# A change to a kernel

A Trainium2 kernel in raw Bass. Each change is traced through the code before it is run; then its result is given, and at the end why.

## The inputs

From the reference program:

~~~python
D_MODEL = 1024
BATCH = 1
SEQ = 256
DEPTH = 2
ATT_HEADS = 8
ATT_HEAD_DIM = 64
ATT_WIDTH = ATT_HEADS * ATT_HEAD_DIM
MLSTM_HEADS = 4
MLSTM_HEAD_DIM = 128
MLSTM_WIDTH = MLSTM_HEADS * MLSTM_HEAD_DIM
CONV_WIDTH = 4
GMLP_GROUPS = 4
GMLP_GROUP_DIM = 128
GMLP_WIDTH = GMLP_GROUPS * GMLP_GROUP_DIM
CHUNK = 128
D_FF = 2816
FFN_RES = 0.5
N_BRANCH = 3
EPS = 1e-6
SPLITS = (3 * ATT_WIDTH, ATT_HEADS,
          2 * MLSTM_WIDTH, MLSTM_WIDTH, MLSTM_HEADS, MLSTM_HEADS, MLSTM_WIDTH,
          2 * GMLP_WIDTH, N_BRANCH * D_MODEL)
D_IN = 3 * ATT_WIDTH + ATT_HEADS + 3 * MLSTM_WIDTH + 2 * MLSTM_HEADS + MLSTM_WIDTH + 2 * GMLP_WIDTH + N_BRANCH * D_MODEL
kernel_name = 'hybrid_fox_mlstm_gmlp_macaron'
_drawn_inputs = setup_inputs
def setup_inputs(seed: int = 0) -> dict:
    key = jax.random.key(seed)
    ks = jax.random.split(key, 25)
    f32 = jnp.float32
    def nrm(k, shape, scale):
        return jax.random.normal(k, shape, f32) * scale
    def gain(k, shape):
        return 1.0 + 0.02 * jax.random.normal(k, shape, f32)
    out_scale = (2 * DEPTH) ** -0.5
    return {
        'x': nrm(ks[0], (BATCH, SEQ, D_MODEL), 1.0),
        'norm_ffn1': gain(ks[1], (DEPTH, D_MODEL)),
        'ffn1_gate': nrm(ks[2], (DEPTH, D_MODEL, D_FF), D_MODEL ** -0.5),
        'ffn1_up': nrm(ks[3], (DEPTH, D_MODEL, D_FF), D_MODEL ** -0.5),
        'ffn1_down': nrm(ks[4], (DEPTH, D_FF, D_MODEL), D_FF ** -0.5 * out_scale),
        'norm_mix': gain(ks[5], (DEPTH, D_MODEL)),
        'w_in': nrm(ks[6], (DEPTH, D_MODEL, D_IN), D_MODEL ** -0.5),
        'b_f_att': jnp.linspace(1.0, 5.0, ATT_HEADS, dtype=f32)[None, :] + nrm(ks[7], (DEPTH, ATT_HEADS), 0.1),
        'b_i_ml': nrm(ks[8], (DEPTH, MLSTM_HEADS), 0.1),
        'b_f_ml': jnp.linspace(3.0, 6.0, MLSTM_HEADS, dtype=f32)[None, :] + nrm(ks[9], (DEPTH, MLSTM_HEADS), 0.1),
        'conv_ml': nrm(ks[10], (DEPTH, CONV_WIDTH, 2 * MLSTM_WIDTH), CONV_WIDTH ** -0.5),
        'norm_ml_head': gain(ks[11], (DEPTH, MLSTM_WIDTH)),
        'norm_gmlp': gain(ks[12], (DEPTH, GMLP_WIDTH)),
        'w_spatial': nrm(ks[13], (DEPTH, GMLP_GROUPS, CHUNK, CHUNK), CHUNK ** -0.5),
        'b_spatial': 1.0 + nrm(ks[14], (DEPTH, GMLP_GROUPS, CHUNK), 0.1),
        'w_br_att': nrm(ks[15], (DEPTH, ATT_WIDTH, D_MODEL), ATT_WIDTH ** -0.5),
        'w_br_ml': nrm(ks[16], (DEPTH, MLSTM_WIDTH, D_MODEL), MLSTM_WIDTH ** -0.5),
        'w_br_gmlp': nrm(ks[17], (DEPTH, GMLP_WIDTH, D_MODEL), GMLP_WIDTH ** -0.5),
        'w_out': nrm(ks[18], (DEPTH, D_MODEL, D_MODEL), D_MODEL ** -0.5 * out_scale),
        'norm_ffn2': gain(ks[19], (DEPTH, D_MODEL)),
        'ffn2_gate': nrm(ks[20], (DEPTH, D_MODEL, D_FF), D_MODEL ** -0.5),
        'ffn2_up': nrm(ks[21], (DEPTH, D_MODEL, D_FF), D_MODEL ** -0.5),
        'ffn2_down': nrm(ks[22], (DEPTH, D_FF, D_MODEL), D_FF ** -0.5 * out_scale),
        'norm_final': gain(ks[23], (D_MODEL,)),
    }
def setup_inputs(seed=0):
    import zlib
    import numpy as np
    out = dict(_drawn_inputs(seed))
    spreads = {}
    factors = {'norm_ffn1': 8.0,
     'norm_mix': 4.808,
     'b_i_ml': 64.0,
     'norm_ml_head': 64.0,
     'norm_gmlp': 27.357,
     'norm_ffn2': 8.0,
     'norm_final': 8.4,
     'b_spatial': 3.741}
    for name, (base, spread) in spreads.items():
        noise = np.random.default_rng([zlib.crc32(name.encode()), seed]).standard_normal(out[name].shape)
        drawn = base * np.exp(spread * noise) if base else spread * noise
        out[name] = __import__('jax').numpy.asarray(drawn.astype(out[name].dtype))
    for name, factor in factors.items():
        out[name] = (out[name] * factor).astype(out[name].dtype)
    return out
~~~

## The kernel

This version passes the check below. Parts that the changes do not touch are left out, as marked.

~~~python
from contextlib import ExitStack
import concourse.bass as bass
from concourse import mybir
F32 = mybir.dt.float32
F32R = mybir.dt.float32r
BF16 = mybir.dt.bfloat16
ALU = mybir.AluOpType
ACT = mybir.ActivationFunctionType
AX = mybir.AxisListType
P = 128
EPS = 1e-6
NEG = -1e30
RING = 3
LOAD_INC = 96
class Chain:
    def __init__(self, engine, sem, layer, per_layer):
        self.engine, self.sem, self.n, self.per_layer = engine, sem, 0, per_layer
        self.base = layer * per_layer
    def __call__(self, instruction):
        instruction.then_inc(self.sem, 1)
        self.n += 1
        self.engine.wait_ge(self.sem, self.base + self.n)
    def end(self):
        assert self.n == self.per_layer, (self.n, self.per_layer)
def trunk(nc, x, norm_ffn1, ffn1_gate, ffn1_up, ffn1_down, norm_mix, w_in, b_f_att, b_i_ml, b_f_ml,
# ... lines 26 to 28 left out
    S = x.shape[1]
    NT = S // P
    KD = D // P
    AH = b_f_att.shape[1]
    MH = b_i_ml.shape[1]
    AW, MW = w_br_att.shape[1], w_br_ml.shape[1]
    DH = AW // AH
    NTAP = conv_ml.shape[1]
    CB = 512
    WB = 256
    NB = DFF // WB
    NGATE = 3 * D // CB
    MF, MI, AF = 0, 32, 64
    SMALL = AF + AH
    GROUP = 3 * CB + AH
    assert NT == 2 and KD == 8 and AW == MW == CB and AH == 2 * MH and DH == 64 and GROUP == 3 * CB + 2 * MH
    FFN_UNITS = 3 * NB
    U_SMALL = FFN_UNITS
    U_WI = U_SMALL + 2
    U_GATE = U_WI + 18
    U_BR = U_GATE + 2 * NGATE
    U_OUT = U_BR + 6
# ... lines 51 to 53 left out
    ATT_SCALE = DH ** -0.5
    ML_SCALE = float(P) ** -0.5
    TURN_BANKS, MERGED_BANKS = (4, 6), (2, 4)
    PROWS = 2 * MH + NTAP * KD
    with ExitStack() as ctx:
        def sb(name, shape, dt=F32):
            return ctx.enter_context(nc.sbuf_tensor(name, shape, dt))
        def sem(name):
            return ctx.enter_context(nc.semaphore(name))
        ps = ctx.enter_context(nc.psum_tensor("ps", [P, 8, 512], F32))
        xs = sb("xs", [P, NT, D])
        xT_hi = sb("xT_hi", [P, KD, S], F32R)
        xT_lo = sb("xT_lo", [P, KD, S], F32R)
# ... lines 67 to 69 left out
        featT = sb("featT", [P, 6, 4, S])
        tokv = sb("tokv", [P, 3, NT, CB])
        gates = sb("gates", [P, NGATE, NT, CB])
# ... lines 73 to 76 left out
        z_rows = sb("z_rows", [P, S])
# ... lines 78 to 85 left out
        wsT = sb("wsT", [P, 4, P])
        lcol = sb("lcol", [P, PROWS])
        lb = sb("lb", [P, 1])
        ident = sb("ident", [P, P])
        ident16 = sb("ident16", [P, P], BF16)
# ... lines 91 to 97 stand in the diff
        h = gates[:, 0, 1, :].rearrange("p (t n) -> p t n", t=NT)
        hT_hi = [yT_hi[:, 0, i:i + 2, :] for i in (0, 2)]
        hT_lo = [yT_lo[:, 0, i:i + 2, :] for i in (0, 2)]
        xhat = scr[:, 0:2 * D].rearrange("p (t n) -> p t n", t=NT)
# ... lines 102 to 110 left out
        w_intra = scr[:, 1024:2048].rearrange("p (c n) -> p c n", c=2)
# ... lines 112 to 119 left out
        prow = gates[0:PROWS, 2, 0, 0:P]
        squared = gates[:, 3:5].rearrange("p b t n -> p b (t n)")
        ssq, rstd = tiny[:, 0:2], tiny[:, 2:4]
# ... lines 123 to 125 left out
        negmax, rsum = tiny[:, 16:24], tiny[:, 24:32]
        rinv = tiny[:, 32:40]
        n_state = tiny[:, 40:44]
        w_inter = tiny[:, 44:48]
        den, rden = tiny[:, 48:56], tiny[:, 56:64]
# ... lines 131 to 142 stand in the diff
        x_ready, ssq_ready, rstd_ready, xhat_ready = sem("x_ready"), sem("ssq_ready"), sem("rstd_ready"), sem("xhat_ready")
        ones_ready = sem("ones_ready")
        xT_turned, xT_hi_ready, xT_lo_ready = sem("xT_turned"), sem("xT_hi_ready"), sem("xT_lo_ready")
# ... lines 146 to 152 stand in the diff
        gelu_v_done, gelu_u_done, gssq_ready, grstd_ready, vhat_ready = (
            sem("gelu_v_done"), sem("gelu_u_done"), sem("gssq_ready"), sem("grstd_ready"), sem("vhat_ready"))
        z_ready, expz_ready, exp1_ready, lnz_ready, ls_ready = (
            sem("z_ready"), sem("expz_ready"), sem("exp1_ready"), sem("lnz_ready"), sem("ls_ready"))
        spatial_done, gm_gained, gm_y_ready, gm_hi_ready, gm_lo_ready = (
            sem("spatial_done"), sem("gm_gained"), sem("gm_y_ready"), sem("gm_hi_ready"), sem("gm_lo_ready"))
        rows_ready, rexp_ready, conv_ready, mlqk_ready = sem("rows_ready"), sem("rexp_ready"), sem("conv_ready"), sem("mlqk_ready")
        decay_done, rT_done, w_intra_ready, rT_ready = sem("decay_done"), sem("rT_done"), sem("w_intra_ready"), sem("rT_ready")
        kq_done, k_turned, k_tok_ready, qk_ready, v_w_ready = (
            sem("kq_done"), sem("k_turned"), sem("k_tok_ready"), sem("qk_ready"), sem("v_w_ready"))
        state_done, intra_done, c_state_ready, n_state_ready = sem("state_done"), sem("intra_done"), sem("c_state_ready"), sem("n_state_ready")
        inter_done, h_num_ready, hsq_ready, hssq_ready, hrstd_ready, hn_ready = (
            sem("inter_done"), sem("h_num_ready"), sem("hsq_ready"), sem("hssq_ready"), sem("hrstd_ready"), sem("hn_ready"))
        ml_turned, so_ready, ml_y_ready, ml_hi_ready, ml_lo_ready = (
            sem("ml_turned"), sem("so_ready"), sem("ml_y_ready"), sem("ml_hi_ready"), sem("ml_lo_ready"))
# ... lines 168 to 174 stand in the diff
            def at(ap, layer):
                return ap[bass.ds(layer, 1)]
            def load(layer, j, slot, parts, turn=0):
                sp.wait_ge(lo_ready, UNITS * layer + j + RING * turn + 1)
                for dst, src in parts:
                    sp.dma_start(dst, src).then_inc(raw_loaded[slot], LOAD_INC // len(parts))
            def gate_up(layer, j, slot, wg, wu, half, t, turn=0):
                dst = w_raw[:, slot, :].rearrange("p (k n) -> p k n", k=4)
# ... lines 183 to 185 left out
            def down(layer, j, slot, wd, t, turn=0):
                dst = w_raw[:, slot, :].rearrange("p (k n) -> p k n", k=2)
# ... lines 188 to 202 left out
            def w_in_block(layer, j, slot, col, half, turn=0):
                dst = w_raw[:, slot, :].rearrange("p (k n) -> p k n", k=4)
                src = at(w_in, layer).rearrange("o (k p) n -> p (o k) n", p=P)[:, 4 * half:4 * half + 4, bass.ds(col, CB)]
                load(layer, j, slot, [(dst[:, k:k + 2, :], src[:, k:k + 2, :]) for k in (0, 2)], turn)
            def rows256(layer, j, slot, w, r):
                dst = w_raw[:, slot, :].rearrange("p (k n) -> p k n", k=2)
# ... lines 209 to 212 left out
            with sp.Fori(0, DEPTH, 1) as l:
# ... lines 214 to 230 left out
                for half in range(2):
                    j = U_SMALL + half
                    dst = w_raw[:, j % RING, 0:4 * SMALL].rearrange("p (k n) -> p k n", k=4)
# ... lines 234 to 318 left out
        def _(act):
            def split(layer, j, turn=0, width=2048):
                slot = j % RING
                act.wait_ge(raw_loaded[slot], LOAD_INC * (UNITS // RING * layer + j // RING + turn + 1))
                act.wait_ge(unit_done, UNITS * layer + j + RING * turn + 1)
                nc.scalar.copy(w_hi[:, slot, 0:width], w_raw[:, slot, 0:width]).then_inc(hi_ready, 1)
            def pe_has(layer, j, turn=0):
                act.wait_ge(unit_done, UNITS * layer + j + RING * turn + RING + 1)
            def turn_in(group, banks=TURN_BANKS, parts=range(4)):
                for i in parts:
                    t, q = i // 2, i % 2
                    act.wait_ge(xT_turned, 4 * group + i + 1)
                    src = ps[:, banks[t] + q, :].rearrange("p (c n) -> p c n", c=4)
                    nc.scalar.copy(xT_hi[:, 4 * q:4 * q + 4, t * P:(t + 1) * P], src).then_inc(xT_hi_ready, 1)
# ... lines 333 to 337 left out
            def silus(layer, call, b, t):
                act.wait_ge(gu0_done, NB * call + t + 1)
                nc.scalar.activation(silu[:, 0, :], ps[:, 4, 0:WB], ACT.Silu, scale=rstd[:, 0:1]).then_inc(silu_done, 1)
            def silu1():
                nc.scalar.activation(silu[:, 1, :], ps[:, 5, 0:WB], ACT.Silu, scale=rstd[:, 1:2]).then_inc(silu_done, 1)
            def hT(call, t, last=0):
                act.wait_ge(hT_turned, NB * call + t + 1)
                nc.scalar.copy(hT_hi[last], ps[:, 6 + last, :].rearrange("p (k n) -> p k n", k=2)).then_inc(hT_hi_ready, 1)
            def ffn(l, call, b, n, next_width=2048):
                split(l, b + RING)
                act.wait_ge(rstd_ready, 2 * n + 2)
# ... lines 349 to 358 left out
                with act.Fori(1, NB - 1, 1) as t:
                    block(t)
                    split(l, b + 3, t)
                    split(l, b + 4, t)
                block(NB - 1)
# ... lines 364 to 392 stand in the diff
                        if b == 4:
                            act.wait_ge(ml_lo_ready, l + 1)
                        act.wait_ge(gate0_done, NGATE * l + b + 1)
# ... lines 396 to 418 stand in the diff
                    order(nc.scalar.activation(rows, z_rows[0:SMALL, :], ACT.Abs))
                    nc.scalar.activation(rows, rows, ACT.Exp, scale=-1.0).then_inc(expz_ready, 1)
                    act.wait_ge(exp1_ready, l + 1)
                    nc.scalar.activation(rows, rows, ACT.Ln).then_inc(lnz_ready, 1)
                def row_exp():
                    act.wait_ge(rows_ready, l + 1)
                    nc.scalar.activation(r_row[0:MH, :], r_row[0:MH, :], ACT.Exp).then_inc(rexp_ready, 1)
                def ml_silu():
# ... lines 427 to 433 stand in the diff
                    act.wait_ge(decay_done, l + 1)
                    nc.scalar.activation(w_intra, ps[:, 6:8, :], ACT.Exp).then_inc(w_intra_ready, 1)
                def ml_k_tok():
                    act.wait_ge(k_turned, l + 1)
                    nc.scalar.copy(k_tok, ps[:, 1, :]).then_inc(k_tok_ready, 1)
                def ml_state():
                    act.wait_ge(state_done, l + 1)
                    nc.scalar.copy(c_state, ps[:, 1, :]).then_inc(c_state_ready, 1)
                def ml_squares():
                    act.wait_ge(h_num_ready, l + 1)
                    nc.scalar.activation(ml_y, scr[:, 2560:3584], ACT.Square).then_inc(hsq_ready, 1)
                def ml_hi():
                    act.wait_ge(ml_y_ready, l + 1)
                    nc.scalar.copy(yT_hi[:, 1].rearrange("p c t -> p (c t)"), ml_y).then_inc(ml_hi_ready, 1)
                def gm_hi():
                    act.wait_ge(gm_y_ready, l + 1)
                    nc.scalar.copy(yT_hi[:, 2].rearrange("p c t -> p (c t)"), gm_y).then_inc(gm_hi_ready, 1)
                def att_exp(p):
                    act.wait_ge(max_ready, 4 * l + p + 1)
                    for e in range(2):
                        for t in range(2):
                            src = ps[:, 2 + e, 0:256] if t else ps[:, 2 + e, 256:384]
                            dst = prob[:, 512 * e:512 * e + 256] if t else prob[:, 512 * e + 256:512 * e + 384]
                            c = 4 * (p % 2) + 2 * e + t
                            nc.scalar.activation(dst, src, ACT.Exp, bias=negmax[:, c:c + 1],
                                                 accum_out=rsum[:, c:c + 1]).then_inc(prob_ready, 1)
                def att_probT(p):
                    act.wait_ge(p_turned, 4 * l + p + 1)
                    dst = probT.rearrange("p (e n) -> p e n", e=2)[:, :, 0:384]
                    nc.scalar.copy(dst, ps[:, 2:4, 0:384]).then_inc(probT_ready, 1)
                def att_yT():
# ... lines 465 to 480 stand in the diff
                split(l, U_FFN2 - 1 + RING)
                ffn(l, 2 * l + 1, U_FFN2, 3 * l + 2)
                order.end()
            squares(3 * DEPTH)
        @block.vector
        def _(dve):
            dve.sem_inc(lo_ready, RING)
            def split(layer, j, turn=0, width=2048):
                slot = j % RING
                dve.wait_ge(hi_ready, UNITS * layer + j + RING * turn + 1)
                nc.vector.tensor_tensor(w_lo[:, slot, 0:width], w_raw[:, slot, 0:width],
                                        w_hi[:, slot, 0:width].bitcast(F32), ALU.subtract).then_inc(lo_ready, 1)
            def pe_has(layer, j, turn=0):
                dve.wait_ge(unit_done, UNITS * layer + j + RING * turn + RING + 1)
# ... lines 495 to 506 left out
            def gained(t, q):
                sl = slice(512 * q, 512 * q + 512)
                nc.vector.tensor_tensor(xhat[:, t, sl], xs[:, t, sl], gain[:, sl], ALU.mult).then_inc(xhat_ready, 1)
            def normed(n, t, q):
                dve.wait_ge(rstd_ready, 2 * n + t + 1)
                sl = slice(512 * q, 512 * q + 512)
                nc.vector.scalar_tensor_tensor(out=xhat[:, t, sl], in0=xs[:, t, sl], scalar=rstd[:, t:t + 1],
                                               in1=gain[:, sl], op0=ALU.mult, op1=ALU.mult).then_inc(xhat_ready, 1)
            def have_gain(n):
                dve.wait_ge(gain_loaded, 16 * (n + 1))
            def lo_in(group, i, banks=TURN_BANKS):
                t, q = i // 2, i % 2
                dve.wait_ge(xT_hi_ready, 4 * group + i + 1)
                src = ps[:, banks[t] + q, :].rearrange("p (c n) -> p c n", c=4)
                sl = (slice(None), slice(4 * q, 4 * q + 4), slice(t * P, (t + 1) * P))
                nc.vector.tensor_tensor(xT_lo[sl], src, xT_hi[sl].bitcast(F32), ALU.subtract).then_inc(xT_lo_ready, 1)
            def hidden(call, t):
                for i in range(NT):
                    dve.wait_ge(silu_done, 2 * NB * call + 2 * t + i + 1)
                    nc.vector.scalar_tensor_tensor(out=h[:, i, :], in0=ps[:, 4 + i, WB:2 * WB], scalar=rstd[:, i:i + 1],
                                                   in1=silu[:, i, :], op0=ALU.mult, op1=ALU.mult).then_inc(h_ready, 1)
# ... lines 528 to 531 left out
            def ffn(l, call, b, next_width=2048):
# ... lines 533 to 539 left out
                with dve.Fori(1, NB - 1, 1) as t:
                    block(t)
                    split(l, b + 3, t)
                    split(l, b + 4, t)
                block(NB - 1)
                hT(call, NB - 1, 1)
                split(l, b + FFN_UNITS, 0, next_width)
# ... lines 547 to 554 stand in the diff
                have_x(3 * l, 1)
                for t in range(NT):
                    for q in range(2):
                        gained(t, q)
# ... lines 559 to 562 left out
                ffn(l, 2 * l, 0, 4 * SMALL)
                split(l, FFN_UNITS + 1, 0, 4 * SMALL)
                n = 3 * l + 1
                for t in range(NT):
                    for q in range(2):
# ... lines 568 to 584 stand in the diff
                        for c in chunks:
                            if back == 0:
                                ins = nc.vector.tensor_scalar(mlqk[:, c, :], ml_raw[:, c, :], taps[j][:, c:c + 1], None, ALU.mult)
# ... lines 588 to 595 left out
                def gm_scale_v():
                    dve.wait_ge(grstd_ready, l + 1)
                    for t in range(NT):
                        ins = nc.vector.tensor_scalar(gm_v[:, t, :], gm_v[:, t, :], grstd[:, t:t + 1], None, ALU.mult)
# ... lines 600 to 611 stand in the diff
                    nc.vector.scalar_tensor_tensor(out=ls_rows[0:SMALL, :], in0=z_rows[0:SMALL, :], scalar=0.0,
                                                   in1=ls_rows[0:SMALL, :], op0=ALU.min, op1=ALU.subtract).then_inc(ls_ready, 1)
                def row_scans():
# ... lines 615 to 627 left out
                    nc.vector.tensor_scalar(m, m, -1.0, None, ALU.mult).then_inc(rows_ready, 1)
                    order(nc.vector.tensor_tensor_scan(negc[AF:AF + AH, :], ls_rows[AF:AF + AH, :], ls_rows[AF:AF + AH, :], 0.0, ALU.add, ALU.bypass))
                    nc.vector.tensor_scalar(negc[AF:AF + AH, :], negc[AF:AF + AH, :], -1.0, None, ALU.mult).then_inc(negc_ready, 1)
                def gm_mix():
# ... lines 632 to 641 left out
                    nc.vector.tensor_tensor(gm_y, gm_y, gm_u, ALU.mult).then_inc(gm_y_ready, 1)
# ... lines 643 to 647 left out
                def gm_lo():
# ... lines 649 to 651 left out
                def ml_weights():
# ... lines 653 to 661 left out
                def ml_n_state():
                    dve.wait_ge(state_done, l + 1)
                    nc.vector.tensor_copy(n_state, ps[:, 7, 0:MH]).then_inc(n_state_ready, 1)
                def ml_outputs():
# ... lines 666 to 682 left out
                def ml_head_norm():
# ... lines 684 to 688 left out
                def ml_gain():
# ... lines 690 to 696 left out
                def ml_lo():
# ... lines 698 to 700 left out
                def att_max(p):
                    dve.wait_ge(score_done, 4 * l + p + 1)
                    nm = negmax[:, 4 * (p % 2):4 * (p % 2) + 4].rearrange("p (e t) -> p e t", e=2)
                    nc.vector.tensor_reduce(nm[:, :, 1:2], ps[:, 2:4, 0:256], AX.X, ALU.max, negate=True)
                    nc.vector.tensor_reduce(nm[:, :, 0:1], ps[:, 2:4, 256:384], AX.X, ALU.max, negate=True).then_inc(max_ready, 1)
                def att_y(p):
                    c = 4 * (p % 2)
                    dve.wait_ge(prob_ready, 16 * l + 4 * p + 4)
                    order(nc.vector.reciprocal(rinv[:, c:c + 4], rsum[:, c:c + 4]))
                    dve.wait_ge(pv_done, 4 * l + p + 1)
                    for t in range(NT):
                        r = rinv[:, c:c + 4].rearrange("p (e t) -> p e t", e=2)[:, :, t:t + 1].to_broadcast([P, 2, DH])
                        dst = y_tok[:, t, 128 * p:128 * p + 128].rearrange("p (e d) -> p e d", e=2)
                        ins = nc.vector.tensor_tensor(dst, ps[:, 2:4, 384 + DH * t:384 + DH * t + DH], r, ALU.mult)
                    ins.then_inc(y_tok_ready, 1)
# ... lines 716 to 720 left out
                def merge(r, o):
                    t, half = o // 2, o % 2
# ... lines 723 to 727 left out
                    dst = merged[:, t, 512 * half:512 * half + 512]
                    first = dst if r == 0 else mtmp[:, o % 2, :]
                    nc.vector.scalar_tensor_tensor(out=first, in0=g, scalar=1.0, in1=ps[:, 4 + o, :],
                                                   op0=ALU.add, op1=ALU.mult).then_inc(br_evac, 1)
                    if r:
                        dve.wait_ge(br_evac, 12 * l + 4 * r + o + 1)
                        ins = nc.vector.tensor_tensor(dst, dst, mtmp[:, o % 2, :], ALU.add)
                        if r == 2:
                            ins.then_inc(merged_ready, 1)
                        else:
# ... lines 738 to 746 stand in the diff
                        36: [lambda o=o: merge(2, o) for o in range(4)]}
# ... lines 748 to 753 stand in the diff
                    lo_in(4 * l + 2, i, MERGED_BANKS)
                for j in range(U_OUT - 2, U_OUT + 2):
                    split(l, j + RING)
# ... lines 757 to 783 left out
        def _(pe):
            pe.sem_inc(unit_done, RING)
            def mm3(dst, x_hi, x_lo, w_h, w_l, first, last, feature_major=False):
                for i, (a, b) in enumerate(((x_hi, w_h), (x_hi, w_l), (x_lo, w_h))):
                    if feature_major:
                        a, b = b, a
                    ins = nc.tensor.matmul(dst, a, b, start=first and i == 0, stop=last and i == 2, skip_group_check=True)
                return ins
# ... lines 792 to 814 left out
            def have_xT(group, i):
                pe.wait_ge(xT_lo_ready, 4 * group + i + 1)
# ... lines 817 to 864 left out
            with pe.Fori(0, DEPTH, 1) as l:
# ... lines 866 to 869 left out
                def feature_block(j, half, bank, turns):
                    begin(l, j, turns)
                    slot = j % RING
                    for c in range(4):
                        for k in range(4):
                            kk = 4 * half + k
                            wk = slice(512 * k + P * c, 512 * k + P * c + P)
                            ins = mm3(ps[:, bank + c // 2, 256 * (c % 2):256 * (c % 2) + 256], xT_hi[:, kk, :], xT_lo[:, kk, :],
# ... lines 878 to 904 stand in the diff
                    for t in range(NT):
                        for k in range(4):
                            xk = (slice(None), 4 + k, slice(t * P, (t + 1) * P))
                            wk = slice(512 * k, 512 * k + 512)
                            ins = mm3(ps[:, 4 + t, :], xT_hi[xk], xT_lo[xk], w_hi[:, slot, wk], w_lo[:, slot, wk], False, k == 3)
                    ins.then_inc(unit_done, 1)
                mm = nc.tensor.matmul
                def spatial():
                    pe.wait_ge(wsT_ready, l + 1)
# ... lines 914 to 918 left out
                                     wsT[:, g4, :], start=True, stop=True)
                    ins.then_inc(spatial_done, 1)
                def decay():
# ... lines 922 to 928 stand in the diff
                           start=True, stop=False, skip_group_check=True)
                        for hd in range(MH):
                            mm(ps[:, 6 + c, P * hd:P * hd + P], head_sel[:, hd, :], negm[:, P * c:P * c + P],
# ... lines 932 to 951 left out
                def state_intra():
                    pe.wait_ge(k_tok_ready, l + 1)
                    pe.wait_ge(v_w_ready, l + 1)
                    for hd in range(MH):
                        sl = slice(P * hd, P * hd + P)
                        mm(ps[:, 1, sl], k_tok[:, sl], v_w[:, sl], start=True, stop=True)
                        ins = mm(ps[:, 7, hd:hd + 1], k_tok[:, sl], tok16[:, 3, hd:hd + 1], start=True, stop=True)
                    ins.then_inc(state_done, 1)
                    pe.wait_ge(qk_ready, l + 1)
                    for c, bank in ((0, 0), (1, 6)):
# ... lines 962 to 975 stand in the diff
                    ins.then_inc(inter_done, 1)
                def turn_heads():
                    pe.wait_ge(hn_ready, l + 1)
                    for hd in range(MH):
                        for c in range(2):
                            ins = nc.tensor.transpose(ps[:, hd // 2, 256 * (hd % 2) + P * c:256 * (hd % 2) + P * c + P],
                                                      hm[:, c, P * hd:P * hd + P], ident[:, :])
# ... lines 983 to 989 stand in the diff
                    for e in range(2):
                        for t in range(NT):
                            dst = ps[:, 2 + e, 0:256] if t else ps[:, 2 + e, 256:384]
                            keys = P * (t + 1)
                            hp = slice(DH * e, DH * e + DH)
                            mm(dst, qT[hp, p, P * t:P * t + P], kT[hp, p, 0:keys], start=True, stop=False, skip_group_check=True)
                            mm(dst, head_sel[:, 2 * p + e, :], negc[:, 0:keys], start=False, stop=False, skip_group_check=True)
                            ins = mm(dst[:, keys - P:keys], ident16[:, :], mask_q[:, :], start=False, stop=True, skip_group_check=True)
                    ins.then_inc(score_done, 1)
                def turn_p(p):
                    pe.wait_ge(prob_ready, 16 * l + 4 * p + 4)
                    for e in range(2):
                        for i in range(3):
                            ins = nc.tensor.transpose(ps[:, 2 + e, P * i:P * i + P], prob[:, 512 * e + P * i:512 * e + P * i + P], ident[:, :])
                    ins.then_inc(p_turned, 1)
                def pv(p):
                    pe.wait_ge(probT_ready, 4 * l + p + 1)
                    for e in range(2):
                        hd = 2 * p + e
                        v = lambda c: att_v[:, c, DH * hd:DH * hd + DH]
                        pt = lambda i: probT[:, 512 * e + P * i:512 * e + P * i + P]
                        mm(ps[:, 2 + e, 384:384 + DH], pt(2), v(0), start=True, stop=True)
                        mm(ps[:, 2 + e, 384 + DH:512], pt(0), v(0), start=True, stop=False)
                        ins = mm(ps[:, 2 + e, 384 + DH:512], pt(1), v(1), start=False, stop=True)
                    ins.then_inc(pv_done, 1)
                def turn_y():
                    pe.wait_ge(y_tok_ready, 4 * l + 4)
                    for c in range(4):
                        for t in range(NT):
                            ins = nc.tensor.transpose(ps[:, 2 + c // 2, 256 * (c % 2) + P * t:256 * (c % 2) + P * t + P],
# ... lines 1020 to 1027 stand in the diff
                    for half in range(2):
# ... lines 1029 to 1035 stand in the diff
                        for f in work.get(U_GATE + 2 * b + half - U_SMALL, []):
                            f()
                for r, ready in enumerate((gm_lo_ready, ml_lo_ready, att_lo_ready)):
                    pe.wait_ge(ready, l + 1)
                    if r == 0:
                        pe.wait_ge(gate_evac, 12 * (l + 1))
                        pe.wait_ge(ml_y_ready, l + 1)
                    for a in range(2):
                        j = U_BR + 2 * r + a
                        begin(l, j)
                        for o in range(4):
                            t, half = o // 2, o % 2
# ... lines 1048 to 1097 left out
~~~

## The check

Each version is built for the chip and then run in the instruction-level simulator with its race detector on. The run must end, and the outputs must be finite and agree with the reference within bounds. A version can fail by a data race, a semaphore race, a deadlock, NaN or inf, wrong values, a read of memory that it has not written, or a refusal by the build. The simulator fills memory that was never written with NaN and refuses most reads of bytes that still belong to an earlier tile.

## Change 1, to the kernel above

~~~diff
--- before.py
+++ after.py
@@ -91,7 +91,8 @@
         mask_q = sb("mask_q", [P, P], BF16)
         mask_k = sb("mask_k", [P, P], BF16)
         zeros16 = sb("zeros16", [P, 512], BF16)
-        ones = sb("ones", [P, 1])
+        ones = sb("ones", [P, P])
+        rstd_row = sb("rstd_row", [P, S])
         tok16 = sb("tok16", [P, 4, MH])
         tiny = sb("tiny", [P, 96])
         silu = gates[:, 0, 0, :].rearrange("p (t n) -> p t n", t=NT)
@@ -131,12 +132,13 @@
         hssq, hrstd = tiny[:, 64:72], tiny[:, 72:80]
         m_prev = tiny[0:MH, 80:81]
         li_row = r_row[:, S:2 * S]
-        dtmp = tiny[:, 84:88]
+        dtmp, half_rstd = tiny[:, 84:88], tiny[:, 88:90]
+        diag = gates[:, 5, 0, 0:S].rearrange("p (t n) -> p t n", t=NT)
         x_loaded, par_loaded, gain_loaded = sem("x_loaded"), sem("par_loaded"), sem("gain_loaded")
         raw_loaded = [sem(f"raw_loaded{i}") for i in range(RING)]
         bias_cleared = sem("bias_cleared")
         const_ready, masks_ready = sem("const_ready"), sem("masks_ready")
-        par_turned, lcol_ready, wsT_copied, wsT_ready = sem("par_turned"), sem("lcol_ready"), sem("wsT_copied"), sem("wsT_ready")
+        par_turned, wsT_copied, wsT_ready = sem("par_turned"), sem("wsT_copied"), sem("wsT_ready")
         hi_ready = sem("hi_ready")
         lo_ready = sem("lo_ready")
         unit_done = sem("unit_done")
@@ -146,7 +148,8 @@
         acc_done = sem("acc_done")
         gu0_done, silu_done, h_ready = sem("gu0_done"), sem("silu_done"), sem("h_ready")
         hT_turned, hT_hi_ready, hT_lo_ready = sem("hT_turned"), sem("hT_hi_ready"), sem("hT_lo_ready")
-        proj_evac = sem("proj_evac")
+        feat_evac, tok_evac = sem("feat_evac"), sem("tok_evac")
+        diag_ready, rstd_row_done, rstd_row_ready = sem("diag_ready"), sem("rstd_row_done"), sem("rstd_row_ready")
         gate0_done, gate_evac = sem("gate0_done"), sem("gate_evac")
         br_done, br_evac, merged_ready = sem("br_done"), sem("br_evac"), sem("merged_ready")
         dve_chain, act_chain, pool_chain = sem("dve_chain"), sem("act_chain"), sem("pool_chain")
@@ -168,7 +171,7 @@
         score_done, max_ready, prob_ready, p_turned, probT_ready, pv_done, y_tok_ready = (
             sem("score_done"), sem("max_ready"), sem("prob_ready"), sem("p_turned"), sem("probT_ready"), sem("pv_done"), sem("y_tok_ready"))
         y_turned, att_hi_ready, att_lo_ready = sem("y_turned"), sem("att_hi_ready"), sem("att_lo_ready")
-        qk_scaled, negc_ready, out_stored = sem("qk_scaled"), sem("negc_ready"), sem("out_stored")
+        negc_ready, out_stored = sem("negc_ready"), sem("out_stored")
         block = ctx.enter_context(nc.Block())
         @block.sync
         def _(sp):
@@ -364,29 +367,28 @@
                 hT(call, NB - 1, 1)
                 split(l, b + FFN_UNITS, 0, next_width)
                 split(l, b + FFN_UNITS + 1, 0, next_width)
-            act.sem_inc(proj_evac, 3)
+            act.sem_inc(tok_evac, 1)
             for j in range(2):
                 split(0, j)
             with act.Fori(0, DEPTH, 1) as l:
-                order = Chain(act, act_chain, l, 3)
+                order = Chain(act, act_chain, l, 4)
                 squares(3 * l, [0])
                 turn_in(4 * l)
                 squares(3 * l, [1])
                 split(l, 2)
                 ffn(l, 2 * l, 0, 3 * l, 4 * SMALL)
                 squares(3 * l + 1)
-                turn_in(4 * l + 1, parts=(0, 1))
+                turn_in(4 * l + 1)
                 split(l, FFN_UNITS - 1 + RING)
-                turn_in(4 * l + 1, parts=(2, 3))
-                def projection(c, g):
-                    pe_has(l, U_WI + 2 * c + 1, 2 * g)
-                    if c < 2:
-                        dst, bank = featT[:, 2 * g + c].rearrange("p c t -> p (c t)"), 2 * c
-                    else:
-                        dst, bank = tokv[:, g].rearrange("p t n -> p (t n)"), 4
-                    nc.scalar.copy(dst, ps[:, bank:bank + 2, :].rearrange("p b n -> p (b n)")).then_inc(proj_evac, 1)
+                act.wait_ge(rstd_ready, 2 * (3 * l + 1) + 2)
+                order(nc.scalar.mul(half_rstd, rstd, 0.5))
+                def projection(g):
+                    pe_has(l, U_WI + 5, 2 * g)
+                    for t in range(NT):
+                        ins = nc.scalar.activation(tokv[:, g, t, :], ps[:, 4 + t, :], ACT.Copy, scale=rstd[:, t:t + 1])
+                    ins.then_inc(tok_evac, 1)
                 def gate_tile(b, t):
-                    nc.scalar.activation(gates[:, b, t, :], ps[:, 4 + t, :], ACT.Tanh, scale=0.5).then_inc(gate_evac, 1)
+                    nc.scalar.activation(gates[:, b, t, :], ps[:, 4 + t, :], ACT.Tanh, scale=half_rstd[:, t:t + 1]).then_inc(gate_evac, 1)
                 def step(s, work):
                     if U_GATE <= s < U_BR and (s - U_GATE) % 2:
                         b = (s - U_GATE) // 2
@@ -396,23 +398,23 @@
                         gate_tile(b, 0)
                         pe_has(l, s)
                         gate_tile(b, 1)
-                    if U_WI <= s < U_GATE and (s - U_WI) % 2:
-                        projection((s - U_WI) // 2 % 3, (s - U_WI) // 6)
+                    if U_WI <= s < U_GATE and (s - U_WI) % 6 == 5:
+                        projection((s - U_WI) // 6)
                     split(l, s + RING)
                     work()
                 def gm_gelu_u():
-                    act.wait_ge(proj_evac, 9 * l + 11)
+                    act.wait_ge(feat_evac, 6 * l + 8)
                     nc.scalar.activation(gm_u, gm_u, ACT.Gelu_apprx_tanh).then_inc(gelu_u_done, 1)
                 def gm_gelu_v():
-                    act.wait_ge(proj_evac, 9 * l + 12)
+                    act.wait_ge(tok_evac, 3 * l + 4)
                     nc.scalar.activation(gm_v[:, :, :], gm_v[:, :, :], ACT.Gelu_apprx_tanh).then_inc(gelu_v_done, 1)
                     act.wait_ge(gelu_v_done, l + 1)
                     order(nc.scalar.activation(hm[:, 0, :], gm_v[:, 0, :], ACT.Square, accum_out=gssq[:, 0:1]))
                     nc.scalar.activation(hm[:, 1, :], gm_v[:, 1, :], ACT.Square,
                                          accum_out=gssq[:, 1:2]).then_inc(gssq_ready, 1)
-                def scale_q():
-                    act.wait_ge(proj_evac, 9 * l + 4)
-                    nc.scalar.mul(featT[:, 0], featT[:, 0], ATT_SCALE).then_inc(qk_scaled, 1)
+                def rstd_rows():
+                    act.wait_ge(rstd_row_done, l + 1)
+                    nc.scalar.copy(rstd_row[:, :], ps[:, 5, 0:S]).then_inc(rstd_row_ready, 1)
                 def log1p():
                     act.wait_ge(z_ready, l + 1)
                     rows = ls_rows[0:SMALL, :]
@@ -427,7 +429,7 @@
                     act.wait_ge(conv_ready, l + 1)
                     nc.scalar.activation(mlqk[:, :, :], mlqk[:, :, :], ACT.Silu).then_inc(mlqk_ready, 1)
                 def ml_out_gate():
-                    act.wait_ge(proj_evac, 9 * l + 10)
+                    act.wait_ge(feat_evac, 6 * l + 7)
                     order(nc.scalar.activation(so, so, ACT.Tanh, scale=0.5))
                     nc.scalar.activation(so, so, ACT.Copy, scale=0.5, bias=0.5).then_inc(so_ready, 1)
                 def ml_decay():
@@ -465,16 +467,16 @@
                     act.wait_ge(y_turned, l + 1)
                     nc.scalar.copy(yT_hi[:, 0].rearrange("p c t -> p (c t)"),
                                    ps[:, 2:4, :].rearrange("p b n -> p (b n)")).then_inc(att_hi_ready, 1)
-                work = {1: [log1p], 2: [row_exp], 4: [scale_q], 14: [ml_silu], 16: [ml_out_gate], 18: [gm_gelu_u],
+                work = {1: [rstd_rows, log1p], 2: [row_exp], 14: [ml_silu], 16: [ml_out_gate], 18: [gm_gelu_u],
                         19: [ml_decay], 20: [lambda: att_exp(0), ml_k_tok], 21: [lambda: att_probT(0), ml_state],
-                        22: [gm_gelu_v], 23: [lambda: att_exp(1), ml_squares], 24: [lambda: att_probT(1)],
-                        25: [ml_hi], 26: [lambda: att_exp(2)], 27: [lambda: att_probT(2), gm_hi],
+                        22: [gm_gelu_v], 23: [lambda: att_exp(1)], 24: [lambda: att_probT(1), ml_squares],
+                        26: [lambda: att_exp(2), ml_hi], 27: [lambda: att_probT(2)], 28: [gm_hi],
                         29: [lambda: att_exp(3)], 30: [lambda: att_probT(3)], 33: [att_yT]}
-                for i in range(U_OUT - U_SMALL):
+                for i in range(U_OUT - U_SMALL - 1):
                     step(U_SMALL + i, lambda i=i: [f() for f in work.get(i, [])])
                 turn_in(4 * l + 2, MERGED_BANKS)
-                for a in range(3):
-                    split(l, U_OUT + a + RING)
+                for j in range(U_OUT - 1, U_OUT + 3):
+                    split(l, j + RING)
                 squares(3 * l + 2, [0])
                 turn_in(4 * l + 3)
                 squares(3 * l + 2, [1])
@@ -547,8 +549,9 @@
             dve.wait_ge(x_loaded, 32)
             dve.sem_inc(x_ready, NT)
             split(0, 0)
+            dve.sem_inc(feat_evac, 2)
             nc.vector.memset(ones[:, :], 1.0).then_inc(ones_ready, 1)
-            DVE_PER_LAYER = 40
+            DVE_PER_LAYER = 41
             with dve.Fori(0, DEPTH, 1) as l:
                 order = Chain(dve, dve_chain, l, DVE_PER_LAYER)
                 have_gain(3 * l)
@@ -568,17 +571,26 @@
                         residual(l, n, FFN_UNITS - 1, t, q)
                 have_gain(n)
                 have_x(n, 1)
-                normed(n, 0, 0)
-                normed(n, 0, 1)
-                lo_in(4 * l + 1, 0)
-                lo_in(4 * l + 1, 1)
-                normed(n, 1, 0)
-                normed(n, 1, 1)
-                lo_in(4 * l + 1, 2)
-                lo_in(4 * l + 1, 3)
+                for t in range(NT):
+                    for q in range(2):
+                        gained(t, q)
+                for i in range(4):
+                    lo_in(4 * l + 1, i)
+                dve.wait_ge(rstd_ready, 2 * n + 2)
+                for t in range(NT):
+                    ins = nc.vector.tensor_scalar(diag[:, t, :], ident[:, :], rstd[:, t:t + 1], None, ALU.mult)
+                ins.then_inc(diag_ready, 1)
                 split(l, FFN_UNITS - 1 + RING)
+                def projection(c, g):
+                    pe_has(l, U_WI + 2 * c + 1, 2 * g)
+                    if c == 0 and g == 0:
+                        dve.wait_ge(rstd_row_ready, l + 1)
+                    nc.vector.scalar_tensor_tensor(
+                        out=featT[:, 2 * g + c], in0=ps[:, 2 * c:2 * c + 2, :].rearrange("p b (h t) -> p (b h) t", h=2),
+                        scalar=ATT_SCALE if c == 0 and g == 0 else 1.0, in1=rstd_row[:, :].unsqueeze(1).to_broadcast([P, 4, S]),
+                        op0=ALU.mult, op1=ALU.mult).then_inc(feat_evac, 1)
                 def conv(chunks):
-                    dve.wait_ge(proj_evac, 9 * l + 3 + 4 + chunks[0] // MH)
+                    dve.wait_ge(feat_evac, 6 * l + 2 + 3 + chunks[0] // MH)
                     taps = [lcol[:, 2 * MH + j * KD:2 * MH + (j + 1) * KD] for j in range(NTAP)]
                     for j in reversed(range(NTAP)):
                         back = NTAP - 1 - j
@@ -600,12 +612,14 @@
                     ins.then_inc(vhat_ready, 1)
                 def log_sigmoid():
                     dve.wait_ge(par_turned, l + 1)
-                    nc.vector.tensor_copy(lcol[:, :], ps[:, 4, 0:PROWS]).then_inc(lcol_ready, 1)
+                    nc.vector.tensor_copy(lcol[:, :], ps[:, 7, 0:PROWS])
                     nc.vector.tensor_copy(wsT[:, :, :].rearrange("p g s -> p (g s)"), ps[:, 6, :]).then_inc(wsT_copied, 1)
                     pe_has(l, U_SMALL + 1)
                     dve.wait_ge(par_loaded, 16 * 8 * (l + 1))
                     dve.wait_ge(masks_ready, 1)
-                    nc.vector.tensor_scalar(z_rows[0:SMALL, :], ps[0:SMALL, 7, 0:S], lb[0:SMALL, 0:1], None, ALU.add).then_inc(z_ready, 1)
+                    dve.wait_ge(rstd_row_ready, l + 1)
+                    order(nc.vector.tensor_tensor(z_rows[0:SMALL, :], ps[0:SMALL, 4, 0:S], rstd_row[0:SMALL, :], ALU.mult))
+                    nc.vector.tensor_scalar(z_rows[0:SMALL, :], z_rows[0:SMALL, :], lb[0:SMALL, 0:1], None, ALU.add).then_inc(z_ready, 1)
                     dve.wait_ge(expz_ready, l + 1)
                     nc.vector.tensor_scalar(ls_rows[0:SMALL, :], ls_rows[0:SMALL, :], 1.0, None, ALU.add).then_inc(exp1_ready, 1)
                     dve.wait_ge(lnz_ready, l + 1)
@@ -738,9 +752,9 @@
                             order(ins)
                 work = {1: [log_sigmoid], 2: [row_scans], 10: [lambda: conv([0, 1])], 11: [lambda: conv([2, 3])],
                         12: [lambda: conv([4, 5])], 13: [lambda: conv([6, 7])], 19: [ml_rows_turned],
-                        20: [lambda: att_max(0), ml_weights], 21: [ml_n_state], 22: [lambda: att_y(0), gm_scale_v, ml_outputs],
-                        23: [lambda: att_max(1), ml_head_norm], 25: [lambda: att_y(1), ml_gain, ml_lo],
-                        26: [lambda: att_max(2), gm_mix], 27: [gm_lo], 28: [lambda: att_y(2)], 29: [lambda: att_max(3)],
+                        20: [lambda: att_max(0), ml_weights], 21: [ml_n_state], 22: [lambda: att_y(0), gm_scale_v],
+                        23: [lambda: att_max(1), ml_outputs], 24: [ml_head_norm], 25: [lambda: att_y(1)],
+                        26: [lambda: att_max(2), ml_gain], 27: [ml_lo, gm_mix], 28: [lambda: att_y(2), gm_lo], 29: [lambda: att_max(3)],
                         31: [lambda: att_y(3)], 33: [att_yT],
                         32: [lambda o=o: merge(0, o) for o in range(4)],
                         34: [lambda o=o: merge(1, o) for o in range(4)],
@@ -748,6 +762,9 @@
                 for i in range(U_OUT - U_SMALL - 1):
                     if i != 36:
                         split(l, U_SMALL + i + RING)
+                    w = U_SMALL + i - U_WI
+                    if 0 <= w < 18 and w % 6 in (1, 3):
+                        projection(w % 6 // 2, w // 6)
                     for f in work.get(i, []):
                         f()
                 for i in range(4):
@@ -878,27 +895,31 @@
                                       w_hi[:, slot, wk], w_lo[:, slot, wk], half == 0 and k == 0 and c % 2 == 0,
                                       half == 1 and k == 3, feature_major=True)
                     ins.then_inc(unit_done, 1)
-                have_xT(4 * l + 1, 3)
                 for half in range(2):
                     j = U_SMALL + half
+                    have_xT(4 * l + 1, 2 + half)
                     begin(l, j)
                     for k in range(4):
                         wk = slice(SMALL * k, SMALL * k + SMALL)
-                        ins = mm3(ps[0:SMALL, 7, 0:S], xT_hi[:, 4 * half + k, :], xT_lo[:, 4 * half + k, :],
+                        ins = mm3(ps[0:SMALL, 4, 0:S], xT_hi[:, 4 * half + k, :], xT_lo[:, 4 * half + k, :],
                                   w_hi[:, j % RING, wk], w_lo[:, j % RING, wk], half == 0 and k == 0, half == 1 and k == 3,
                                   feature_major=True)
                     ins.then_inc(unit_done, 1)
                 pe.wait_ge(par_loaded, 16 * 8 * (l + 1))
                 for g in range(4):
                     nc.tensor.transpose(ps[:, 6, P * g:P * g + P], spat_in[:, g, :], ident[:, :])
-                nc.tensor.transpose(ps[:, 4, 0:PROWS], prow, ident[0:PROWS, 0:PROWS]).then_inc(par_turned, 1)
+                nc.tensor.transpose(ps[:, 7, 0:PROWS], prow, ident[0:PROWS, 0:PROWS]).then_inc(par_turned, 1)
+                pe.wait_ge(diag_ready, l + 1)
+                pe.wait_ge(ones_ready, 1)
+                nc.tensor.matmul(ps[:, 5, 0:S], ones[:, :], diag.rearrange("p t n -> p (t n)"), start=True, stop=True).then_inc(rstd_row_done, 1)
                 with pe.Fori(0, 3, 1) as g:
                     for c in range(4):
                         if c % 2 == 0:
-                            pe.wait_ge(proj_evac, 9 * l + 3 * g + c // 2 + 1)
+                            pe.wait_ge(feat_evac, 6 * l + 2 * g + c // 2 + 1)
                         feature_block(U_WI + c, c % 2, c - c % 2, 2 * g)
-                    pe.wait_ge(proj_evac, 9 * l + 3 * g + 3)
-                    pe.wait_ge(lcol_ready, l + 1)
+                    pe.wait_ge(tok_evac, 3 * l + g + 1)
+                    pe.wait_ge(z_ready, l + 1)
+                    pe.wait_ge(rstd_row_ready, l + 1)
                     tok_block(l, U_WI + 4, 0, 4, lambda t: None, gate0_done, 2 * g)
                     begin(l, U_WI + 5, 2 * g)
                     slot = (U_WI + 5) % RING
@@ -922,7 +943,7 @@
                     pe.wait_ge(rows_ready, l + 1)
                     pe.wait_ge(masks_ready, 1)
                     pe.wait_ge(wsT_copied, l + 1)
-                    pe.wait_ge(proj_evac, 9 * l + 11)
+                    pe.wait_ge(feat_evac, 6 * l + 8)
                     for c in range(2):
                         bank = ps[:, 6 + c, :]
                         mm(bank, g_row[:, P * c:P * c + P], head_sel[:, 0:MH, :].rearrange("p h t -> p (h t)"),
@@ -962,14 +983,14 @@
                         for hd in range(MH):
                             sl = slice(P * hd, P * hd + P)
                             mm(ps[:, bank, sl], w_intra[:, c, sl], ml_v[:, c, sl], start=True, stop=True)
+                def denominators():
+                    pe.wait_ge(n_state_ready, l + 1)
+                    for c in range(2):
+                        for hd in range(MH):
+                            mm(ps[:, 7, 8 + 4 * c + hd:9 + 4 * c + hd], w_intra[:, c, P * hd:P * hd + P], ones[:, 0:1],
+                               start=True, stop=True)
                 def inter():
                     pe.wait_ge(c_state_ready, l + 1)
-                    pe.wait_ge(n_state_ready, l + 1)
-                    pe.wait_ge(ones_ready, 1)
-                    for c in range(2):
-                        for hd in range(MH):
-                            mm(ps[:, 7, 8 + 4 * c + hd:9 + 4 * c + hd], w_intra[:, c, P * hd:P * hd + P], ones[:, :],
-                               start=True, stop=True)
                     for hd in range(MH):
                         mm(ps[:, 1, P * hd:P * hd + P], mlqk[:, hd, P:S], c_state[:, P * hd:P * hd + P], start=True, stop=True)
                         ins = mm(ps[:, 7, 16 + hd:17 + hd], mlqk[:, hd, P:S], n_state[:, hd:hd + 1], start=True, stop=True)
@@ -983,7 +1004,6 @@
                     ins.then_inc(ml_turned, 1)
                 def score(p):
                     if p == 0:
-                        pe.wait_ge(qk_scaled, l + 1)
                         pe.wait_ge(negc_ready, l + 1)
                     if p:
                         pe.wait_ge(y_tok_ready, 4 * l + p)
@@ -1020,8 +1040,9 @@
                                                       y_tok[:, t, P * c:P * c + P], ident[:, :])
                     ins.then_inc(y_turned, 1)
                 work = {20: [lambda: score(0), key_query], 21: [lambda: turn_p(0), state_intra],
-                        22: [lambda: pv(0), inter], 23: [lambda: score(1)], 24: [lambda: turn_p(1)],
-                        25: [lambda: pv(1), turn_heads, spatial], 26: [lambda: score(2)], 27: [lambda: turn_p(2)], 28: [lambda: pv(2)],
+                        22: [lambda: pv(0), denominators], 23: [lambda: score(1), inter], 24: [lambda: turn_p(1)],
+                        25: [lambda: pv(1)], 26: [lambda: score(2), turn_heads, spatial], 27: [lambda: turn_p(2)],
+                        28: [lambda: pv(2)],
                         29: [lambda: score(3)], 30: [lambda: turn_p(3)], 31: [lambda: pv(3)], 33: [turn_y]}
                 decay()
                 for b in range(NGATE):
@@ -1029,7 +1050,7 @@
                         def wait_tile(t):
                             if half == 0 and b == 0:
                                 if t == 0:
-                                    pe.wait_ge(proj_evac, 9 * l + 12)
+                                    pe.wait_ge(tok_evac, 3 * l + 4)
                             elif half == 0:
                                 pe.wait_ge(gate_evac, 12 * l + 2 * (b - 1) + t + 1)
                         tok_block(l, U_GATE + 2 * b + half, half, 4, wait_tile, gate0_done)
~~~

### Trace

1. Hunks in diff order.
- `ones` becomes [P, P]; `rstd_row` [P, S] is new.
- `half_rstd` is `tiny[:, 88:90]`; `diag` is `gates[:, 5, 0, 0:S]`. `lcol_ready`, `proj_evac` and `qk_scaled` go; `feat_evac`, `tok_evac`, `diag_ready`, `rstd_row_done` and `rstd_row_ready` come.
- Scalar engine: chain 3 to 4, one `turn_in` of four parts, `half_rstd`, `projection(g)` for banks 4 and 5 only, gate scale, `rstd_rows`, later work slots, a shorter step loop.
- Vector engine: `sem_inc(feat_evac, 2)`, chain 40 to 41, `gained` for `normed`, `diag`, `projection(c, g)` on banks 0 to 3, `lcol` from bank 7, z from bank 4, later slots.
- Tensor engine: small projection in bank 4, parameter turn in bank 7, ones matmul in bank 5, new waits, `denominators` split from `inter`, moved slots.

2. Algebra. `xhat` is now x times gain, and rstd is applied per token afterwards. ones.T @ diag gives `sum_p ident[p,n]*rstd[p,t]`, so column 128t+n holds token n's rstd on every partition. q and k use `rstd_row`, q also `ATT_SCALE`; tokv uses `scale=rstd[:, t:t + 1]`; gates use half rstd inside Tanh; z is multiplied before `lb` is added. Every consumer of the projections is scaled exactly once.

3. `feat_evac` counts. It starts at 2, plus 6 per layer. The wait is `6 * l + 2 * g + c // 2 + 1`. For l=0: g=0 asks 1 and 2, met by the start; g=1 asks 3 (projection(0,0) freed banks 0 and 1) and 4; g=2 asks 5 and 6. For l=1, g=0 asks 7 and 8, the last two of layer 0. `conv([0, 1])` asks 6l+5, which is featT[2]; `conv([4, 5])` asks 6l+6. Projections run at w = 1, 3, 7, 9, 13, 15, that is i = 3, 5, 9, 11, 15, 17; conv at i=10 and i=12 finds 5 and 6 already issued. The output gate asks 6l+7 (featT[4]) and gelu_u 6l+8 (featT[5]). All match.

4. `tok_evac` starts at 1, plus 3 per layer. PE asks 3l+g+1: 1, 2, 3; then 3l+4 before the first gate tile. The increment sits on the second of two activations; ScalarE's queue is strict FIFO per the Trainium skill's PSUM page, so bank 4's read precedes it.

5. Is bank 4 free for the small projection? Half 0 waits `have_xT(4 * l + 1, 2)`, so parts 0 to 2 are evacuated; it reads k 0 to 3, which are parts 0 and 2. Half 1 waits part 3 and reads parts 1 and 3. Banks 5, 6 and 7 are written only after that wait.

6. Who releases banks 4, 5 and 7? Before `tok_block`, `pe.wait_ge(z_ready, l + 1)` follows the chained read of bank 4, and `rstd_row_ready` follows the copy out of bank 5. Bank 7 is read by the lcol copy, which lost its own increment; the next Vector instruction increments `wsT_copied`, and `decay` waits for it. VectorE is also strict FIFO. Conv's later read of lcol comes after waits, the new `order(...)` included.

7. Could step i=1 deadlock? PE turns the parameters, then waits `diag_ready`. VectorE issues diag before its step loop, after `rstd_ready`, which depends on ScalarE's `squares(3 * l + 1)`, placed before `turn_in`. ScalarE at i=1 runs `rstd_rows` and then `log1p`; VectorE's z needs `rstd_row_ready`, and log1p needs z. There is no cycle.

8. New reads. VectorE reads `ident` for diag: PE's earlier transposes used it, and PE, then `xT_turned`, then `xT_hi_ready` leads to `lo_in` before diag. `ones` is ordered by `ones_ready`; denominators follow on the same engine. `half_rstd` follows its `rstd_ready` wait and the chain. `tiny` columns 88:90 lie past `dtmp` 84:88 and within 96.

9. Does diag's place in gates clash? `squared` covers b=3 and 4, prow b=2, silu and h b=0. `gate_tile(5, 0)` follows `rstd_row_done` through ScalarE. The preceding layer's `merge` reads gates on VectorE itself, and VectorE's own later `br_evac` waits cover those reads. The aliases in lines 112 to 119, `spat_in` perhaps among them, are left out, so this is only partly checked.

10. Operand rules. The Vector projection has one PSUM input (banks 2c and 2c+1, merged stride 256) and one SBUF input with a zero-step broadcast, starting on partition 0. The z multiply likewise has one PSUM tensor. A per-partition scale on ACTIVATE is allowed. fp32 matmul width is 256, within one bank.

11. Chains. ScalarE: half_rstd, log1p, gelu_v, out gate = 4. VectorE gains one, z: 41.

12. Removed `qk_scaled`: score follows decay's `6 * l + 8` wait on PE, so featT[0] and featT[1] are written. `ml_v` is covered by 3l+4 before any step-20 work, and VectorE reaches it after `score_done`.

13. Moved slots. PE 22 `denominators` waits `n_state_ready` before bank 7 columns 8 to 15; those are lone start/stop matmuls, so cleared bits lose no open sum. PE 23: score(1), then inter waiting `c_state_ready` (ScalarE 21). Vector 23: att_max(1), then ml_outputs. ScalarE 24: probT(1), then squares; Vector 24: head norm. PE 26: score(2), then turn_heads on `hn_ready`. Vector 26: ml_gain; ScalarE 26: ml_hi; Vector 27: ml_lo. Gate b=4 waits `ml_lo_ready` at i=29, after 27. gm: spatial at PE 26, mix at Vector 27, hi at ScalarE 28, lo at Vector 28. Each wait looks back or to an earlier item of the same slot, so there is no cycle. Bodies of ml_outputs, gm_mix and spatial are left out, but their relative order is kept.

14. ScalarE tail. Steps now end at i=36 (U_OUT is U_SMALL+38), then `turn_in`, then splits U_OUT-1 to U_OUT+2 plus RING: the same set as before. Merged turning needs units 36 and 37, whose weights were split at i=33 and 34. No stall.

15. `rstd` is rewritten only after the next `squares`, behind ScalarE's last tokv reads; diag's read is earlier, through `diag_ready`. `rstd_row` for the next layer is written after ScalarE waited 6l+8, past all Vector reads.

16. Space grows by 508 + 1024 = 1532 bytes per partition; the total cannot be formed, since several buffers are unprinted.

17. Weighing. No fault was found. The riskiest new access is PE reusing banks 4 and 5 after the z and rstd row, closed by the `z_ready` and `rstd_row_ready` waits. What remains open is the unprinted aliases beside diag, and the space. The forecast is a pass.

Verdict before the run: it passes the check (chance of passing: 80 in 100).

### Result

The version passed the check.

## Why change 1 passed

A near version failed with a data race:

~~~text
PsumBankConflict: PSUM bank conflict (core 0): PE WRITE(ps) and the earlier Activation READ(ps) both use PSUM bank 7, partitions 0-31, and nothing orders them: the earlier instruction is Activation instruction #80 and engine PE is only synchronized with Activation instructions through #79.
Prior Instruction I-1093 : ACT TensorCopy wait:S[xT_turned]>=R[Activation_tmp_1090] out=[dt.float32r@xT_hi_set+1152:[[2048, 128], [256, 4], [1, 128]]] in=[dt.float32@ps_set+3584:[[4096, 128], [1, 512]]]  update:S[xT_hi_ready]++1
[cut]
~~~

From that version to this one (the hunks that bear on the fault; one other is left out):

~~~diff
--- before.py
+++ after.py
@@ -613,5 +613,5 @@
                 def log_sigmoid():
                     dve.wait_ge(par_turned, l + 1)
-                    nc.vector.tensor_copy(lcol[:, :], ps[:, 4, 0:PROWS]).then_inc(lcol_ready, 1)
+                    nc.vector.tensor_copy(lcol[:, :], ps[:, 7, 0:PROWS])
                     nc.vector.tensor_copy(wsT[:, :, :].rearrange("p g s -> p (g s)"), ps[:, 6, :]).then_inc(wsT_copied, 1)
                     pe_has(l, U_SMALL + 1)
@@ -619,5 +619,5 @@
                     dve.wait_ge(masks_ready, 1)
                     dve.wait_ge(rstd_row_ready, l + 1)
-                    order(nc.vector.tensor_tensor(z_rows[0:SMALL, :], ps[0:SMALL, 7, 0:S], rstd_row[0:SMALL, :], ALU.mult))
+                    order(nc.vector.tensor_tensor(z_rows[0:SMALL, :], ps[0:SMALL, 4, 0:S], rstd_row[0:SMALL, :], ALU.mult))
                     nc.vector.tensor_scalar(z_rows[0:SMALL, :], z_rows[0:SMALL, :], lb[0:SMALL, 0:1], None, ALU.add).then_inc(z_ready, 1)
                     dve.wait_ge(expz_ready, l + 1)
@@ -902,5 +902,5 @@
                     for k in range(4):
                         wk = slice(SMALL * k, SMALL * k + SMALL)
-                        ins = mm3(ps[0:SMALL, 7, 0:S], xT_hi[:, 4 * half + k, :], xT_lo[:, 4 * half + k, :],
+                        ins = mm3(ps[0:SMALL, 4, 0:S], xT_hi[:, 4 * half + k, :], xT_lo[:, 4 * half + k, :],
                                   w_hi[:, j % RING, wk], w_lo[:, j % RING, wk], half == 0 and k == 0, half == 1 and k == 3,
                                   feature_major=True)
@@ -909,5 +909,5 @@
                 for g in range(4):
                     nc.tensor.transpose(ps[:, 6, P * g:P * g + P], spat_in[:, g, :], ident[:, :])
-                nc.tensor.transpose(ps[:, 4, 0:PROWS], prow, ident[0:PROWS, 0:PROWS]).then_inc(par_turned, 1)
+                nc.tensor.transpose(ps[:, 7, 0:PROWS], prow, ident[0:PROWS, 0:PROWS]).then_inc(par_turned, 1)
                 pe.wait_ge(diag_ready, l + 1)
                 pe.wait_ge(ones_ready, 1)
@@ -919,5 +919,5 @@
                         feature_block(U_WI + c, c % 2, c - c % 2, 2 * g)
                     pe.wait_ge(tok_evac, 3 * l + g + 1)
-                    pe.wait_ge(lcol_ready, l + 1)
+                    pe.wait_ge(z_ready, l + 1)
                     pe.wait_ge(rstd_row_ready, l + 1)
                     tok_block(l, U_WI + 4, 0, 4, lambda t: None, gate0_done, 2 * g)
~~~

The easiest place to break was the small projection. The change replaces `have_xT(4 * l + 1, 3)` with `have_xT(4 * l + 1, 2 + half)`, so half 0 starts after only parts 0, 1 and 2 are evacuated.

`TURN_BANKS` is (4, 6), so part 0 lies in bank 4 and part 3 in bank 7. This version writes `ps[0:SMALL, 4, 0:S]`, and part 0 is already read when half 0 begins.

The near version wrote `ps[0:SMALL, 7, 0:S]` under the same wait. The Activation read in its message starts at `ps_set+3584`, which is 7 × 512, and its output at `xT_hi_set+1152` is 4 × 256 + 128: q = 1, t = 1, part 3. PE knew Activation only through #79, and #80 was that copy. The message does not print the PE instruction, but in the hunks shown the small projection is the only PE write that the repair takes out of bank 7, and half 1 waits for part 3, so the write is half 0's matmul. Before the change, the wait for part 3 protected bank 7.

The parameter turn now takes bank 7, but it is issued behind half 1's wait for part 3. Bank 4 is handed to `tok_block` by `pe.wait_ge(z_ready, l + 1)`.

The deciding rule, two engines in one bank and quadrant must be ordered, comes from the message and agrees with the Trainium skill's PSUM page.

The trace in hindsight. The forecast was right. Step 5 decided it: half 0 waits for parts 0 to 2, and banks 5, 6 and 7 are written only after part 3's wait. It does not spell out that part 0 is what sat in bank 4. Step 6 closes the later reuse with `z_ready`, `rstd_row_ready` and `wsT_copied`. The recounts hold: 2 + 6 per layer, four and 41 chain links, 1532 bytes. Step 9 (unprinted aliases beside `diag`) and step 16 (space total) were left open on left-out lines; the pass settles both for the build and the simulator. Step 13 leaned on the unseen bodies of `ml_outputs`, `gm_mix` and `spatial`. A chip run is not run.

To carry over. When a wait for a whole group of PSUM evacuations is loosened to a part of it, check not only that the operands read are covered but that the bank written is one whose evacuation the shorter wait includes, or whose earlier reads another wait covers.
